# A change to a kernel

A Trainium2 kernel in Tile. Each change is traced through the code before it is run; then its result is given, and at the end why.

## The inputs

From the reference program:

~~~python
D_MODEL = 1024
BATCH = 1
SEQ = 1024
DEPTH = 1
GRID_W = 64
CTX_LEN = 256
N_MIXERS = 2
N_HY_LAYERS = (DEPTH + N_MIXERS - 1) // N_MIXERS
N_ML_LAYERS = DEPTH // N_MIXERS
EPS = 1e-6
SHORT_W = 3
HY_EMB_BANDS = 16
HY_EMB_DIM = 1 + 2 * HY_EMB_BANDS
HY_FILTER_WIDTH = 64
HY_MAX_DECAY = math.log(1e-2) / 0.3
HY_MIN_DECAY = math.log(1e-2) / 1.5
ML_INNER = 2 * D_MODEL
ML_HEADS = 4
ML_HEAD_DIM = ML_INNER // ML_HEADS
ML_QKV_BLOCK = 4
ML_N_BLOCKS = ML_INNER // ML_QKV_BLOCK
ML_CHUNK = 128
ML_NORM_EPS = 1e-5
FFN_HIDDEN = 2816
kernel_name = 'hyena_mlstm_prefix_dit'
~~~

The reference program's inputs, by name, type and shape:

~~~text
x: float32 [1, 1024, 1024]
c: float32 [1, 1024]
ctx: float32 [1, 256, 1024]
c_ctx: float32 [1024]
mod_w: float32 [1, 1024, 6144]
mod_b: float32 [1, 6144]
norm_g: float32 [1, 2, 1024]
final_g: float32 [1024]
hy_w_in: float32 [1, 1024, 3072]
hy_b_in: float32 [1, 3072]
hy_sc_w: float32 [1, 3, 3072]
hy_sc_b: float32 [1, 3072]
hy_f_w1: float32 [1, 33, 64]
hy_f_b1: float32 [1, 64]
hy_f_w2: float32 [1, 64, 64]
hy_f_b2: float32 [1, 64]
hy_f_w3: float32 [1, 64, 64]
hy_f_b3: float32 [1, 64]
hy_f_wout: float32 [1, 64, 2048]
hy_freq: float32 [1, 64]
hy_bias: float32 [1, 1024]
hy_w_out: float32 [1, 1024, 1024]
hy_b_out: float32 [1, 1024]
ml_w_in: float32 [0, 1024, 4096]
ml_conv_w: float32 [0, 3, 2048]
ml_conv_b: float32 [0, 2048]
ml_wq: float32 [0, 512, 4, 4]
ml_wk: float32 [0, 512, 4, 4]
ml_wv: float32 [0, 512, 4, 4]
ml_w_gate: float32 [0, 6144, 16]
ml_b_gate: float32 [0, 16]
ml_norm_w: float32 [0, 2048]
ml_skip: float32 [0, 2048]
ml_w_down: float32 [0, 2048, 1024]
ffn_w_up: float32 [1, 1024, 5632]
ffn_conv_w: float32 [1, 3, 3, 2816]
ffn_conv_b: float32 [1, 2816]
ffn_w_down: float32 [1, 2816, 1024]
~~~

## The kernel

This version passes the check below. Parts that the changes do not touch are left out, as marked.

~~~python
import math
from contextlib import ExitStack
import numpy as np
import concourse.bass as bass
import concourse.tile as tile
from concourse import mybir
from concourse._compat import with_exitstack
F32 = mybir.dt.float32
F32R = mybir.dt.float32r
AF = mybir.ActivationFunctionType
ALU = mybir.AluOpType
PSUM = bass.MemoryType.PSUM
DRAM = bass.MemoryType.DRAM
L = 1024
D = 1024
NF = 2048
FH = 2816
NHT = FH // 128
KT = D // 128
# ... lines 20 to 34 left out
    ("ks0", 4.5, 5.625, 7.875), ("mod4", 3.75, 4.875, 6.375), ("switch", 7, 7, 7),
    ("za0", 7.875, 8.125, 8.125), ("ks1", 7.5, 11.75, 17.125), ("zb0", 9, 13.125, 16.75),
    ("za1", 16, 16.125, 17.25), ("mod3", 17.625, 17.625, 18.75), ("zb1", 17.625, 19.625, 21.875),
    ("ga0", 17.875, 20, 22.375), ("ga1", 22.875, 22.875, 22.875),
]
class Kern:
    def __init__(self, ctx, tc, a):
# ... lines 42 to 57 stand in the diff
        self.wp = self.pool("wp", bufs=2)
# ... lines 59 to 64 stand in the diff
        with ExitStack() as s1:
            self.fp = s1.enter_context(tc.tile_pool(name="fp", bufs=2))
            s2 = s1.enter_context(ExitStack())
            self.sp = s2.enter_context(tc.tile_pool(name="sp", bufs=1))
            self.filter_loads()
            self.more_consts()
            self.first_loads()
# ... lines 72 to 75 left out
            self.wsplit(1)
            self.hT, self.q = {}, {}
            with tc.high_priority():
                self.first_norm(0)
            self.wsplit(2)
# ... lines 81 to 84 left out
            self.pads = [self.xtile(i, [128, L + 2], f"pad{i}") for i in range(2)]
            for p in self.pads:
                nc.vector.memset(p[:, 0:1], 0.0)
                nc.vector.memset(p[:, L + 1:L + 2], 0.0)
            self.main = self.main_gen()
            self.weave(s1, s2)
            self.qsplit(0, 4, 8)
            for cp in range(2, 4):
                self.opmm(0, 0, cp)
                self.qsplit(1, 4 * cp - 8, 4 * cp - 4)
# ... lines 95 to 101 stand in the diff
    def weave(self, s1, s2):
        def switch():
            s2.close()
            self.np_ = s1.enter_context(self.tc.tile_pool(name="np", bufs=1))
            yield 1
        nk, ns, nb = (16 + OFF[k][-1] for k in "ksb")
        na, ng = (8 + OFF[k][-1] for k in "ag")
        make = {
            "kern0": (nk, lambda: self.kern0), "mod2": (8, lambda: self.mod_gen(2, (6, 7))),
            "kern1": (nk, lambda: self.kern_gen(1)), "ks0": (ns, lambda: self.kspec_gen(0)),
            "mod4": (8, lambda: self.mod_gen(4, (7,))), "switch": (1, switch),
            "za0": (na, lambda: self.zfft_a(0)), "ks1": (ns, lambda: self.kspec_gen(1)),
            "zb0": (nb, lambda: self.zfft_b(0)), "za1": (na, lambda: self.zfft_a(1)),
            "mod3": (8, lambda: self.mod_gen(3, (2, 3))), "zb1": (nb, lambda: self.zfft_b(1)),
# ... lines 116 to 118 left out
        for i, (name, t0, tm, t1) in enumerate(PLAN):
            n = make[name][0]
            for k in range(n):
                f = 2 * (k + 1) / n
                ev.append((t0 + (tm - t0) * f if f < 1 else tm + (t1 - tm) * (f - 1), i, k, name))
        ev.sort()
        gens, m = {}, 0
        for t, _, k, name in ev:
            while m < 26 and m < t - 1e-9:
                next(self.main)
# ... lines 129 to 131 left out
            next(gens[name])
        for _ in self.main:
            pass
        for g in gens.values():
            assert next(g, None) is None
    def consts(self):
# ... lines 138 to 141 left out
        self.scl = cp.tile([128, KT], F32, name="scl")
        nc.scalar.activation(out=self.scl, in_=self.cvec, func=AF.Silu)
        self.mshift = {ch: cp.tile([128, KT], F32, name=f"mod{ch}") for ch in (0, 1, 3, 4)}
        self.invn = cp.tile([128, KT], F32, name="invn")
        dr = self.dr
        self.dk = dr.tile([16, 128, D], F32, name="dk")
        self.kd = dr.tile([16, 128, D], F32, name="kd")
# ... lines 149 to 154 stand in the diff
        eng.dma_start(out=t, in_=self.a[name])
        return t
    def more_consts(self):
        nc, a, cp = self.nc, self.a, self.cp
        self.ident = self.vec("eye", [128, 128], nc.scalar)
        self.modb = self.vec("mod_b", [128, 6, KT], nc.scalar)
        self.ng = self.vec("norm_g", [128, 2, KT], nc.scalar)
# ... lines 162 to 164 left out
        self.cw = self.vec("ffn_conv_w", [128, NHT, 9], nc.gpsimd)
        self.cb = self.vec("ffn_conv_b", [128, NHT], nc.gpsimd)
    def htile(self, k, th, hl, name, dt=F32R):
        return self.hp.tile([128, 512], dt, tag=f"h{hl}{k}_{th}", name=name)
    def ftile(self, tag, name, dt=F32, bufs=3):
        if tag in ("h", "l"):
            bufs = 4
        return self.fp.tile([128, 512], dt, tag=tag, name=name, bufs=bufs)
    def rp(self, name):
        return self.fp.tile([128, D], F32, tag="rp", name=name, bufs=4)
    def filter_loads(self):
        nc, a, sp = self.nc, self.a, self.sp
        fw = self.fp.tile([128, 512], F32, tag="az", name="fw", bufs=1)
        nc.vector.memset(fw, 0.0)
        self.fw = [fw[0:66 if i == 0 else 128, 128 * i:128 * i + 128] for i in range(3)]
        pos = self.rp("pos")
# ... lines 181 to 186 left out
        for i, n in ((1, "hy_f_w2"), (2, "hy_f_w3")):
            for h in range(2):
                pr = slice(64 * h, 64 * h + 64)
                nc.gpsimd.dma_start(out=self.fw[i][pr, pr], in_=a[n])
    def filter_late(self):
# ... lines 192 to 194 left out
        self.split(self.woh, self.wol, self.wo)
# ... lines 196 to 203 left out
    def filter_mlp(self):
# ... lines 205 to 215 left out
        nc.vector.tensor_scalar(out=fb, in0=fv[:, 0:3], scalar1=fv[:, 3:4], scalar2=None, op0=ALU.mult)
        cur = [self.pos[hf][0:66] for hf in range(2)]
        for ly, w in enumerate(self.fw):
            for hf in range(2):
                p = self.bank("ax", f"mlp{hf}{ly}")
                nc.tensor.matmul(out=p, lhsT=w, rhs=cur[hf], start=True, stop=True)
                pre = self.rp(f"pre{hf}{ly}")[:, 0:512]
                nc.scalar.activation(out=pre, in_=p, func=AF.Identity, scale=fv[:, 3:4], bias=fb[:, ly:ly + 1])
                n = self.ftile("o", f"n{hf}{ly}")
                nc.vector.tensor_scalar(out=n, in0=pre, scalar1=1.0 / (2 * math.pi), scalar2=MAGIC, op0=ALU.mult, op1=ALU.add)
                nc.vector.tensor_scalar(out=n, in0=n, scalar1=MAGIC, scalar2=None, op0=ALU.subtract)
                for c in (C1, C2):
                    nc.vector.scalar_tensor_tensor(out=pre, in0=n, scalar=-c, in1=pre, op0=ALU.mult, op1=ALU.add)
                nc.vector.tensor_scalar(out=pre, in0=pre, scalar1=PI_LO, scalar2=-PI_LO, op0=ALU.min, op1=ALU.max)
                h = self.ftile("t1", f"hs{hf}{ly}", bufs=2)
                nc.scalar.activation(out=h, in_=pre, func=AF.Sin)
                cur[hf] = h
        for hf in range(2):
            hv = cur[hf].rearrange("p (n i s) -> p n i s", n=8, i=16)
            for g in range(2):
                pr = slice(64 * g, 64 * g + 64)
                o = 64 * g + 32 * hf
                dh = self.s_h[pr, :, o:o + 32].rearrange("p i (n s) -> p n i s", n=8)
                dl = self.s_l[pr, :, o:o + 32].rearrange("p i (n s) -> p n i s", n=8)
                nc.scalar.activation(out=dh, in_=hv[pr], func=AF.Copy)
# ... lines 241 to 249 stand in the diff
            else:
                nc.vector.scalar_tensor_tensor(out=acc, in0=w, scalar=self.scl[:, kt:kt + 1], in1=acc, op0=ALU.mult, op1=ALU.add)
            if kt == KT - 1:
                if ch in (3, 4):
                    p = self.bank("ax", f"mv{ch}")
                    for j in range(KT):
                        nc.tensor.matmul(out=p[:, j:j + 1], lhsT=acc[:, j * 128:j * 128 + 128], rhs=self.ones[:, 0:1], start=True, stop=True)
                    self.mod_fin(ch, p)
                else:
                    self.mod_row(ch, acc)
            yield 1
    def mod_fin(self, ch, p):
        nc = self.nc
        t = self.mshift[ch]
        nc.vector.tensor_tensor(out=t, in0=p[:, 0:KT], in1=self.modb[:, ch], op=ALU.add)
        if ch in (1, 4):
# ... lines 266 to 280 stand in the diff
            nc.sync.dma_start(out=self.dg[0][:, hs], in_=o)
    def mods_start(self, ch, dv):
        nc = self.nc
        ps = [self.bank("mm", f"ms{ch}{h}") for h in range(2)]
        acc = [self.ftile("hl"[h], f"msa{ch}{h}") for h in range(2)]
        pe = [kt for kt in range(KT) if kt not in dv]
        def fold():
            for h in range(2):
                nc.vector.tensor_tensor(out=acc[h][0:1], in0=ps[h][0:1], in1=acc[h][0:1], op=ALU.add)
        for kt in range(KT):
            if kt == dv[-1] > pe[-1]:
                fold()
            for h in range(2):
                wv = self.msw[ch, kt, h]
                if kt == dv[0]:
                    nc.vector.tensor_scalar(out=acc[h], in0=wv, scalar1=self.scl[:, kt:kt + 1], scalar2=None, op0=ALU.mult)
                elif kt in dv:
                    nc.vector.scalar_tensor_tensor(out=acc[h], in0=wv, scalar=self.scl[:, kt:kt + 1], in1=acc[h], op0=ALU.mult, op1=ALU.add)
                else:
                    nc.tensor.matmul(out=ps[h][0:1], lhsT=self.scl[:, kt:kt + 1], rhs=wv, start=kt == pe[0], stop=kt == pe[-1])
        if pe[-1] > dv[-1]:
            fold()
        p = self.bank("ax", f"mv{ch}")
        for h in range(2):
            for j in range(4):
                js = slice(j * 128, j * 128 + 128)
                nc.tensor.matmul(out=p[:, h * 4 + j:h * 4 + j + 1], lhsT=acc[h][:, js], rhs=self.ones[:, 0:1], start=True, stop=True)
        self.mod_fin(ch, p)
    def rstd(self, ss, n, name):
        nc, cp = self.nc, self.cp
        v = cp.tile([128, n], F32, tag="rs_v", name=name + "v", bufs=2)
        nc.vector.tensor_scalar(out=v, in0=ss, scalar1=1.0 / D, scalar2=EPS, op0=ALU.mult, op1=ALU.add)
        r = cp.tile([128, n], F32, tag="rs_r", name=name + "r", bufs=2)
        nc.scalar.activation(out=r, in_=v, func=AF.Sqrt)
        nc.vector.reciprocal(out=r, in_=r)
        t = cp.tile([128, n], F32, tag="rs_t", name=name + "t", bufs=2)
        nc.vector.tensor_tensor(out=t, in0=r, in1=r, op=ALU.mult)
        nc.vector.tensor_tensor(out=t, in0=t, in1=v, op=ALU.mult)
        nc.vector.tensor_scalar(out=t, in0=t, scalar1=-0.5, scalar2=1.5, op0=ALU.mult, op1=ALU.add)
        nc.vector.tensor_tensor(out=r, in0=r, in1=t, op=ALU.mult)
        return r
    def norm_pre(self, xs, junk, name, mid=None):
        nc, cp = self.nc, self.cp
        ss = cp.tile([128, len(xs)], F32, tag="ss", name=name + "ss", bufs=2)
        for j, (x, _) in enumerate(xs):
            nc.scalar.activation(out=junk(), in_=x, func=AF.Square, accum_out=ss[:, j:j + 1])
        if mid:
            mid()
        r = self.rstd(ss, len(xs), name)
        for j, (x, xn) in enumerate(xs):
            if x is xn and int(name[2]) * 4 + j in XA:
                nc.scalar.activation(out=xn, in_=x, func=AF.Copy, scale=r[:, j:j + 1])
                continue
            nc.vector.tensor_scalar(out=xn, in0=x, scalar1=r[:, j:j + 1], scalar2=None, op0=ALU.mult)
    def norm_T(self, xs, g, sh, dst, tmpf, name):
        nc = self.nc
        for kt in range(KT):
            p = self.bank("ax", f"{name}p{kt}")
            for j, (_, xn) in enumerate(xs):
                nc.tensor.transpose(out=p[:, j * 128:j * 128 + 128], in_=xn[:, kt * 128:kt * 128 + 128], identity=self.ident)
            t = tmpf(f"{name}t{kt}")
            if kt % 2 == 0:
# ... lines 343 to 350 stand in the diff
        for t in range(8):
            xt = self.xtile(t, [128, D], f"xin{t}")
            self.xin.append(xt)
        self.msw = {}
        n = 0
        for step in ORDER:
            if step[0] == "w":
# ... lines 358 to 361 left out
            else:
                _, ch, k0, k1 = step
                for kt in range(k0, k1):
                    for h in range(2):
                        w = self.htile(n // 4, n % 4 // 2, "hl"[n % 2], f"mw{ch}_{kt}{h}", F32)
                        n += 1
                        c0 = ch * D + h * 512
                        nc.sync.dma_start(out=w, in_=a["mod_w"][kt * 128:kt * 128 + 128, c0:c0 + 512])
                        self.msw[ch, kt, h] = w
# ... lines 371 to 373 left out
    def first_pre(self, th):
        self.norm_pre([(x, x) for x in self.xin[th * 4:th * 4 + 4]], lambda: self.sp.tile([128, D], F32, tag="kacc", name="junk"), f"n1{th}")
    def first_norm(self, th):
        nc, a = self.nc, self.a
        xt = self.xin[th * 4:th * 4 + 4]
        def dst(kt):
            h = self.htile(kt, th, "h", f"hTh{kt}_{th}")
            l = self.htile(kt, th, "l", f"hTl{kt}_{th}")
            self.hT[kt, th] = (h, l)
            return h, l
        self.norm_T([(x, x) for x in xt], self.mshift[1], self.mshift[0], dst,
                    lambda n: self.rp(n)[:, 0:512], f"n1{th}")
# ... lines 386 to 395 left out
    def kern_gen(self, hf):
# ... lines 397 to 399 left out
        acc = self.kacc
        def s0(it, d):
# ... lines 402 to 407 left out
        def s1(it, d):
# ... lines 409 to 418 left out
            if i == 0:
# ... lines 420 to 425 left out
                pc = self.bank("ax", f"pc{hf}")
# ... lines 427 to 435 left out
        def m2(it, d):
            i, hf = it
            d["p2"] = p2 = self.bank("ax", f"ka{i}{hf}")
            self.mm3(p2, self.akh, self.akl, *d["hl"], True, True)
        def s3(it, d):
            i, hf = it
            o = self.ftile("o", f"ko{i}{hf}")
            nc.scalar.activation(out=o, in_=d["p2"], func=AF.Copy)
            nc.sync.dma_start(out=self.dk[:, i * 8:i * 8 + 8, hf * 512:hf * 512 + 512], in_=o)
        yield from self.pipe(list(zip(OFF["k"], (s0, s1, s2, m2, s3))), [(i, hf) for i in range(15, -1, -1)])
    def bmat(self, name, k2):
        b = self.fp.tile([128, 256], F32R, tag="bm", name=f"{name}{k2}", bufs=4)
        self.nc.gpsimd.dma_start(out=b, in_=self.a[name][k2])
        return b[:, 0:128], b[:, 128:256]
    def kspec_gen(self, hf):
        nc = self.nc
        cs = slice(hf * 512, hf * 512 + 512)
        pair = {}
        def ld(k2, d):
            if k2 % 2 == 0:
                pair[k2] = pair[k2 + 1] = r = self.rp(f"kr{k2}{hf}").rearrange("p (k c) -> p k c", k=2)
# ... lines 457 to 459 left out
        def s1(k2, d):
            h = self.ftile("h", f"krh{k2}{hf}", F32R)
            l = self.ftile("l", f"krl{k2}{hf}", F32R)
            self.split(h, l, pair[k2][:, k2 % 2])
            d["hl"] = h, l
        def m1(k2, d):
            d["p"] = p = self.bank("ax", f"ks{k2}{hf}")
            self.mm3(p, *d["bm"], *d["hl"], True, True)
        def s2(k2, d):
            o = self.ftile("o", f"kso{k2}{hf}")
            nc.scalar.activation(out=o, in_=d["p"], func=AF.Copy)
            nc.sync.dma_start(out=self.kd[k2, :, cs], in_=o)
        yield from self.pipe(list(zip(OFF["s"], (ld, lb, s1, m1, s2))), range(16))
    def wplan(self):
        a = self.a
        seq = []
        for ct in range(8):
            seq += [(f"in{8 + ct}", a["hy_w_in"][8 + ct], None), (f"in{16 + ct}", a["hy_w_in"][16 + ct], None)]
# ... lines 478 to 486 stand in the diff
        while len(self.wraw) < min(n, len(self.wseq)):
            name, src, cp = self.wseq[len(self.wraw)]
            raw = self.wp.tile([128, D], F32, tag="raw", name="wr" + name, bufs=2)
            nc.sync.dma_start(out=raw if cp is None else raw.rearrange("p (a b) -> p a b", a=2), in_=src)
            self.wraw.append(raw)
    def wsplit(self, n):
        nc = self.nc
        while len(self.wspl) < min(n, len(self.wseq)):
            i = len(self.wspl)
            self.wload(i + 1)
            name, _, cp = self.wseq[i]
            raw = self.wraw[i]
            if name in self.late:
                i = self.late[name]
                hl = tuple([self.htile(2 * i + b, 0, hl, f"w{hl}{name}{b}") for b in range(2)] for hl in "hl")
                for b in range(2):
                    self.split(hl[0][b], hl[1][b], raw[:, b * 512:b * 512 + 512])
                self.wspl.append(hl)
                continue
            h = self.wp.tile([128, D], F32R, tag="wh", name="wh" + name, bufs=2)
            l = self.wp.tile([128, D], F32R, tag="wl", name="wl" + name, bufs=2)
            if cp is None:
                self.split(h, l, raw)
            else:
                for b in range(2):
                    bs = slice(b * 512, b * 512 + 512)
                    sc = self.invn[:, 2 * cp + b:2 * cp + b + 1]
                    nc.scalar.activation(out=h[:, bs], in_=raw[:, bs], func=AF.Copy, scale=sc)
                    nc.vector.scalar_tensor_tensor(out=l[:, bs], in0=raw[:, bs], scalar=sc, in1=h[:, bs].bitcast(F32), op0=ALU.mult, op1=ALU.subtract)
            self.wspl.append((h, l))
    def wnext(self, name):
        i = self.wi
        self.wi += 1
        assert self.wseq[i][0] == name, (self.wseq[i][0], name)
        self.wsplit(i + 1)
        self.wload(i + 3)
        self.wsplit(i + 2)
        return self.wspl[i]
    def proj(self, name, tags=("mm", "mm")):
        return self.projs([name], tags)[0]
    def projs(self, names, tags=("mm", "mm")):
        w = [self.wnext(n) for n in names]
        ps = [[self.bank(tags[h], f"{n}p{h}") for h in range(2)] for n in names]
        for h in range(2):
            for kt in range(KT):
                ks = slice(kt * 128, kt * 128 + 128)
                rh, rl = self.hT[kt, h]
                for p, (wh, wl) in zip(ps, w):
                    self.mm3(p[h], wh[:, ks], wl[:, ks], rh, rl, kt == 0, kt == KT - 1)
        return ps
    def inproj(self, ct, out, ps=None):
        nc = self.nc
        ps = ps or self.proj(f"in{ct}")
        pad = self.pads[self.npad % 2]
# ... lines 541 to 548 left out
    def main_gen(self):
# ... lines 550 to 552 left out
        for ct in range(8):
            ps = self.projs([f"in{8 + ct}", f"in{16 + ct}"]) if ct == 0 else (None, None)
            x1 = self.xtile(2, [128, L], f"x1_{ct}")
# ... lines 556 to 579 left out
    def zfft_a(self, hf):
# ... lines 581 to 583 left out
        def s0(q, d):
# ... lines 585 to 672 left out
    def gate_gen(self, hf):
# ... lines 674 to 678 left out
        def s0(ip, d):
# ... lines 680 to 701 left out
        def s3(ip, d):
            pt = d["pt"]
            if hf == 1:
                if ip == 0:
                    self.y1 = [self.np_.tile([128, L], F32, tag=f"z{c}", name=f"y1_{c}") for c in range(4)]
                for c in range(4):
                    yv = self.y1[c].rearrange("p (n i r) -> p n i r", n=16, i=8)[:, :, ip]
                    nc.scalar.activation(out=yv, in_=pt[:, c * 128:c * 128 + 128].rearrange("p (r n) -> p n r", n=16), func=AF.Copy)
                return
            for c in range(4):
                xv = self.x0[hf * 4 + c].rearrange("p (n i r) -> p n i r", n=16, i=8)[:, :, ip]
                nc.vector.tensor_tensor(out=xv, in0=pt[:, c * 128:c * 128 + 128].rearrange("p (r n) -> p n r", n=16), in1=xv, op=ALU.mult)
        yield from self.pipe(list(zip(OFF["g"], (s0, s1, m1, s2, m2, s3))), range(8))
    def qsplit(self, th, c0, c1):
        nc, q = self.nc, self.q
        ts = slice(th * 512, th * 512 + 512)
        for ct in range(c0, c1):
            x = self.x0[ct][:, ts]
            if ct >= 4:
                nc.vector.tensor_tensor(out=x, in0=x, in1=self.y1[ct - 4][:, ts], op=ALU.mult)
            h = self.htile(ct, th, "h", f"qh{ct}_{th}")
            l = self.htile(ct, th, "l", f"ql{ct}_{th}")
            self.split(h, l, x)
            q[ct, th] = (h, l)
    def opmm(self, th, dh, cp):
        if cp == 0:
            self.ops = [self.bank("mm" if dh == 0 else "ax", f"op{th}{dh}{j}") for j in range(4)]
        wh, wl = self.wnext(f"o{th}{dh}{cp}")
        for b in range(2):
            ct = 2 * cp + b
            bs = slice(b * 512, b * 512 + 512)
            qh, ql = self.q[ct, th]
            for j in range(4):
                js = slice(j * 128, j * 128 + 128)
                self.mm3(self.ops[j], qh[:, js], ql[:, js], wh[:, bs], wl[:, bs], ct == 0, ct == KT - 1)
    def outproj(self):
        nc, a, op = self.nc, self.a, self.op
        g1 = op.tile([128, D], F32, tag="bc0", name="g1")
        nc.sync.dma_start(out=g1, in_=self.dg[0])
        g1b = op.tile([128, D], F32, tag="bc1", name="g1b")
# ... lines 742 to 748 stand in the diff
                t = th * 4 + j
                nc.sync.dma_start(out=x1[j], in_=a["x"][t * 128:t * 128 + 128])
                nc.vector.tensor_tensor(out=x1[j], in0=x1[j], in1=g1b, op=ALU.add)
            def evac(j, dh):
                ds = slice(dh * 512, dh * 512 + 512)
                t = op.tile([128, 512], F32, tag="ot", name=f"ot{th}{dh}{j}", bufs=2)
                nc.vector.tensor_tensor(out=t, in0=ps[j], in1=g1[:, ds], op=ALU.mult)
                nc.vector.tensor_tensor(out=x1[j][:, ds], in0=x1[j][:, ds], in1=t, op=ALU.add)
# ... lines 757 to 759 left out
                    load(cp)
            ps = self.ops
            for cp in range(4):
                self.opmm(th, 1, cp)
                if th == 0:
                    load(cp)
                evac(cp, 0)
# ... lines 767 to 824 stand in the diff
            th, kt = divmod(len(self.uspl), NHT)
            ur = self.op.tile([128, 512], F32, tag="nt", name=f"ur{th}{kt}", bufs=2)
            nc.sync.dma_start(out=ur, in_=self.du[kt, :, th * 512:th * 512 + 512])
            h = self.htile(kt % 8, 1, "h", f"uh{th}{kt}")
# ... lines 829 to 842 stand in the diff
                js = slice(j * 128, j * 128 + 128)
                for dh in dhs:
                    for kt, uh, ul, wh, wl in kts:
# ... lines 846 to 851 stand in the diff
                self.usplit(th * NHT + kt + 3)
                uh, ul = self.uspl[th * NHT + kt]
                group.append((kt, uh, ul, wh, wl))
                if (th and kt == 0) or kt >= NHT - LAST:
                    continue
                if kt == 0:
                    for dh in (1, 0):
# ... lines 859 to 864 left out
            if th == 0:
                self.wsplit(self.wi + 2)
            for j in range(4):
                mms(j, group)
                self.finish(th, j, ps[j], g2, fg)
    late = {}
    def finish(self, th, j, ps, g2, fg):
        nc, op = self.nc, self.op
        n = f"{th}{j}"
        t = th * 4 + j
        y = op.tile([128, D], F32, tag=f"xn{j % 2}", name="y" + n)
        ss = op.tile([128, 2], F32, tag="ss2", name="ssf" + n, bufs=2)
        jk = op.tile([128, D], F32, tag="junk", name="jk" + n)
        halves = [slice(0, 512), slice(512, 1024)]
        last = th == 1 and j >= 2
        yf = y
        if last and j == 3:
            yf = op.tile([128, D], F32, tag="macc", name="yf")
        for dh, ds in enumerate(halves):
            nc.vector.tensor_tensor(out=y[:, ds], in0=ps[dh], in1=g2[:, ds], op=ALU.mult)
            nc.vector.tensor_tensor(out=y[:, ds], in0=y[:, ds], in1=self.x1[t][:, ds], op=ALU.add)
            nc.scalar.activation(out=jk[:, ds], in_=y[:, ds], func=AF.Square, accum_out=ss[:, dh:dh + 1])
            if last:
                nc.vector.tensor_tensor(out=yf[:, ds], in0=y[:, ds], in1=fg[:, ds], op=ALU.mult)
        s1 = op.tile([128, 1], F32, tag="ss1", name="sst" + n, bufs=2)
        nc.vector.tensor_tensor(out=s1, in0=ss[:, 0:1], in1=ss[:, 1:2], op=ALU.add)
        r = self.rstd(s1, 1, "rf" + n)
        o = op.tile([128, D], F32, tag=f"xn{2 + j % 2}", name="of" + n)
        dst = self.a["out"][t * 128:t * 128 + 128]
        if last:
            for dh, ds in enumerate(halves):
                if j == 3 and dh == 0:
                    nc.vector.tensor_scalar(out=o[:, ds], in0=yf[:, ds], scalar1=r, scalar2=None, op0=ALU.mult)
                else:
                    nc.scalar.activation(out=o[:, ds], in_=yf[:, ds], func=AF.Copy, scale=r)
                nc.sync.dma_start(out=dst[:, ds], in_=o[:, ds])
        else:
            nc.vector.scalar_tensor_tensor(out=o, in0=y, scalar=r, in1=fg, op0=ALU.mult, op1=ALU.mult)
            nc.sync.dma_start(out=dst, in_=o)
# ... lines 904 to 909 left out
def _hilo(x):
    hi = _r12(x)
    lo = _r12(x - hi)
    return hi.astype(np.float32), lo.astype(np.float32)
def _constants():
    p = np.arange(128)
    n2, n1s = p // 4, p % 4
    A = np.zeros((128, 128))
# ... lines 918 to 929 left out
    B = np.zeros((16, 128, 128))
    Bi = np.zeros((16, 128, 128))
    for k2 in range(1, 16):
        th = 2 * np.pi * ((n1[:, None] * (k2 + 32 * k1)[None, :]) % NF) / NF
# ... lines 934 to 944 left out
    th = 2 * np.pi * ((n1[:, None] * k[None, :]) % NF) / NF
# ... lines 946 to 978 left out
    time = 4 * i[None, :] + n1s[:, None] + 64 * n2[:, None]
    tt = np.where(time < L, time, NF - time)
# ... lines 981 to 985 left out
    bh, bl = _hilo(B)
# ... lines 987 to 1046 left out
~~~

## The check

Each version is built for the chip and then run in the instruction-level simulator with its race detector on. The run must end, and the outputs must be finite and agree with the reference within bounds. A version can fail by a data race, a semaphore race, a deadlock, NaN or inf, wrong values, a read of memory that it has not written, or a refusal by the build. The simulator fills memory that was never written with NaN and refuses most reads of bytes that still belong to an earlier tile. Tile gives a tile its slot at its first write; tiles of one tag take their slots in the order in which the code first writes them, while other ready work may be reordered; a deadlock over slots is found when the kernel is built.

## Change 1, to the kernel above

~~~diff
--- before.py
+++ after.py
@@ -42,16 +42,17 @@
         self.ctx, self.tc, self.nc, self.a = ctx, tc, tc.nc, a
     def pool(self, name, **kw):
         return self.ctx.enter_context(self.tc.tile_pool(name=name, **kw))
-    def mm3(self, out, lh, ll, rh, rl, start, stop):
+    def mm3(self, out, lh, ll, rh, rl, start, stop, **kw):
         mm = self.nc.tensor.matmul
-        mm(out=out, lhsT=lh, rhs=rh, start=start, stop=False)
-        mm(out=out, lhsT=lh, rhs=rl, start=False, stop=False)
-        mm(out=out, lhsT=ll, rhs=rh, start=False, stop=stop)
+        mm(out=out, lhsT=lh, rhs=rh, start=start, stop=False, **kw)
+        mm(out=out, lhsT=lh, rhs=rl, start=False, stop=False, **kw)
+        mm(out=out, lhsT=ll, rhs=rh, start=False, stop=stop, **kw)
     def split(self, hi, lo, src):
         self.nc.scalar.activation(out=hi, in_=src, func=AF.Copy)
         self.nc.vector.tensor_tensor(out=lo, in0=src, in1=hi.bitcast(F32), op=ALU.subtract)
     def bank(self, tag, name):
-        return self.ps.tile([128, 512], F32, tag=tag, name=name, bufs=4)
+        pool = self.ps if tag == "mm" else self.pa
+        return pool.tile([128, 512], F32, tag=tag, name=name, bufs=4)
     def run(self):
         nc, a, tc = self.nc, self.a, self.tc
         self.cp = self.pool("cp", bufs=1)
@@ -59,6 +60,8 @@
         self.hp = self.pool("hp", bufs=1)
         self.xp = self.pool("xp", bufs=1)
         self.ps = self.pool("ps", bufs=4, space=PSUM)
+        self.pas = self.ctx.enter_context(ExitStack())
+        self.pa = self.pas.enter_context(self.tc.tile_pool(name="pa", bufs=4, space=PSUM))
         self.dr = self.pool("dr", bufs=1, space=DRAM)
         self.consts()
         self.wplan()
@@ -95,7 +98,11 @@
         self.fp = None
         self.op = self.pool("op", bufs=1)
         self.outproj()
-        self.ffn_up()
+        with ExitStack() as s:
+            self.pas.close()
+            self.pc = s.enter_context(tc.tile_pool(name="pc", bufs=2, space=PSUM))
+            self.ffn_up()
+        self.pa = self.pool("pa2", bufs=4, space=PSUM)
         self.ffn_down()
     def xtile(self, i, shape, name):
         return self.xp.tile(shape, F32, tag=f"x{i}", name=name)
@@ -149,6 +156,7 @@
         self.dz = [dr.tile([16, 128, 512], F32, name=f"dz{h}") for h in range(2)]
         self.dd = [dr.tile([16, 128, 512], F32, name=f"dd{h}") for h in range(2)]
         self.du = dr.tile([NHT, 128, L], F32, name="du")
+        self.dx = dr.tile([8, 128, D], F32, name="dx")
         self.dg = [dr.tile([128, D], F32, name=f"dg{i}") for i in range(2)]
     def vec(self, name, shape, eng):
         t = self.cp.tile(shape, F32, name="v_" + name)
@@ -241,9 +249,9 @@
                 nc.vector.tensor_tensor(out=dl, in0=hv[pr], in1=dh.bitcast(F32), op=ALU.subtract)
     def mod_gen(self, ch, tags):
         nc, a = self.nc, self.a
-        acc = self.rp(f"macc{ch}") if self.fp else self.op.tile([128, D], F32, tag="macc", name=f"macc{ch}")
+        acc = self.rp(f"macc{ch}") if self.fp else self.op.tile([128, D], F32, tag="bc0", name=f"macc{ch}")
         for kt in range(KT):
-            w = self.op.tile([128, D], F32, tag="junk", name=f"mw{ch}_{kt}") if ch == 5 else self.xtile(tags[kt % len(tags)], [128, D], f"mw{ch}_{kt}")
+            w = self.op.tile([128, D], F32, tag="bc1", name=f"mw{ch}_{kt}") if ch == 5 else self.xtile(tags[kt % len(tags)], [128, D], f"mw{ch}_{kt}")
             nc.sync.dma_start(out=w, in_=a["mod_w"][kt * 128:kt * 128 + 128, ch * D:ch * D + D])
             if kt == 0:
                 nc.vector.tensor_scalar(out=acc, in0=w, scalar1=self.scl[:, 0:1], scalar2=None, op0=ALU.mult)
@@ -266,15 +274,16 @@
             nc.vector.scalar_tensor_tensor(out=t, in0=t, scalar=1.0, in1=self.ng[:, ch // 4], op0=ALU.add, op1=ALU.mult)
     def mod_row(self, ch, acc):
         nc = self.nc
-        b = self.rp(f"mrow{ch}") if self.fp else self.op.tile([128, D], F32, tag="junk", name=f"mrow{ch}")
+        b = self.rp(f"mrow{ch}") if self.fp else self.op.tile([128, D], F32, tag="bc1", name=f"mrow{ch}")
         nc.sync.dma_start(out=b[0:1], in_=self.a["mod_b_row"][:, ch * D:ch * D + D])
         nc.vector.tensor_tensor(out=acc[0:1], in0=acc[0:1], in1=b[0:1], op=ALU.add)
         for h in range(2):
             hs = slice(h * 512, h * 512 + 512)
-            p = self.bank("ax", f"mr{ch}{h}")
+            p = self.bank("mm" if ch == 5 else "ax", f"mr{ch}{h}")
             nc.tensor.matmul(out=p, lhsT=self.ones, rhs=acc[:, hs], start=True, stop=True)
             if ch == 5:
-                nc.scalar.activation(out=self.g2[:, hs], in_=p, func=AF.Copy)
+                nc.scalar.activation(out=acc[:, hs], in_=p, func=AF.Copy)
+                self.g2 = acc
                 continue
             o = self.ftile("o", f"mro{ch}{h}")
             nc.scalar.activation(out=o, in_=p, func=AF.Copy)
@@ -343,8 +352,9 @@
                 nc.scalar.activation(out=t, in_=p, func=AF.Identity, scale=g[:, kt:kt + 1], bias=sh[:, kt:kt + 1])
             else:
                 nc.vector.tensor_scalar(out=t, in0=p, scalar1=g[:, kt:kt + 1], scalar2=sh[:, kt:kt + 1], op0=ALU.mult, op1=ALU.add)
-            h, l = dst(kt)
-            self.split(h, l, t)
+            hl = dst(kt)
+            if hl:
+                self.split(*hl, t)
     def first_loads(self):
         nc, a = self.nc, self.a
         self.xin = []
@@ -478,9 +488,6 @@
         seq += [(f"in{ct}", a["hy_w_in"][ct], None) for ct in range(8)]
         wo = a["hy_w_out"].rearrange("(j a p) d -> j p a d", a=2, p=128)
         seq += [(f"o{th}{dh}{cp}", wo[cp][:, :, dh * 512:dh * 512 + 512], cp) for th in range(2) for dh in range(2) for cp in range(4)]
-        for t in range(NHT):
-            seq += [(f"ug{t}", a["ffn_w_up"][NHT + t], None), (f"ua{t}", a["ffn_w_up"][t], None)]
-        seq += [(f"d{th}{kt}", a["ffn_w_down"][kt * 128:kt * 128 + 128], None) for th in range(2) for kt in range(NHT)]
         self.wseq, self.wraw, self.wspl, self.wi, self.uspl = seq, [], [], 0, []
     def wload(self, n):
         nc = self.nc
@@ -742,7 +749,6 @@
         nc.sync.dma_start(out=g1b, in_=a["hy_b_out"].broadcast_to([128, D]))
         nc.vector.tensor_tensor(out=g1b, in0=g1b, in1=g1, op=ALU.mult)
         self.x1 = [self.xtile(t, [128, D], f"x1o_{t}") for t in range(8)]
-        h2T = {}
         for th in range(2):
             x1 = self.x1[th * 4:th * 4 + 4]
             def load(j):
@@ -767,58 +773,153 @@
             ps = self.ops
             for j in range(4):
                 evac(j, 1)
-            def dst(kt):
-                if th == 0:
-                    h = op.tile([128, 512], F32R, tag=f"h2h{kt}", name=f"h2h{kt}_0")
-                    l = op.tile([128, 512], F32R, tag=f"h2l{kt}", name=f"h2l{kt}_0")
-                else:
-                    h = self.htile(kt, 0, "h", f"h2h{kt}_1")
-                    l = self.htile(kt, 0, "l", f"h2l{kt}_1")
-                h2T[kt, th] = (h, l)
-                return h, l
+            for j in range(4):
+                nc.sync.dma_start(out=self.dx[th * 4 + j], in_=x1[j])
             xn = [op.tile([128, D], F32, tag=f"xn{j}", name=f"xn{th}{j}") for j in range(4)]
             xs = [(x1[j], xn[j]) for j in range(4)]
-            self.norm_pre(xs, lambda: op.tile([128, D], F32, tag="junk", name="junk2"), f"n2{th}",
-                          (lambda: self.wsplit(self.wi + 2)) if th else None)
-            self.norm_T(xs, self.mshift[4], self.mshift[3], dst,
-                        lambda n: op.tile([128, 512], F32, tag="nt", name=n, bufs=2), f"n2{th}")
-        self.hT = h2T
+            self.norm_pre(xs, lambda: op.tile([128, D], F32, tag="junk", name="junk2"), f"n2{th}")
+            if th == 0:
+                self.braw = [self.xtile(j, [128, 2, 512], f"braw{j}") for j in range(4)]
+                self.B = {}
+            else:
+                t = [op.tile([128, 2, 512], F32, tag=f"bc{j}", name=f"b12_{j}") for j in range(2)]
+                self.b12 = [t[j // 2][:, j % 2] for j in range(4)]
+            self.norm_T(xs, self.mshift[4], self.mshift[3], self.b0 if th == 0 else self.b1, self.braw0 if th == 0 else self.braw1, f"n2{th}")
+    def braw0(self, name):
+        kt = int(name[-1])
+        return self.braw[kt % 4][:, kt // 4]
+    def braw1(self, name):
+        kt = int(name[-1])
+        if kt < 4:
+            return self.b12[kt]
+        self.b22 = self.op.tile([128, 512], F32, tag="nt", name=name, bufs=2)
+        return self.b22
+    def b0(self, kt):
+        h, l = (self.op.tile([128, 512], F32R, tag=f"h2{x}{kt}", name=f"b{x}{kt}") for x in "hl")
+        self.B[("11", "21")[kt // 4], kt % 4] = (h, l)
+        return h, l
+    def b1(self, kt):
+        nc, j = self.nc, kt % 4
+        r, b12 = self.braw[j], self.b12[j]
+        def put(which, out, in0, in1, k, th):
+            nc.vector.tensor_tensor(out=out, in0=in0, in1=in1, op=ALU.subtract)
+            h, l = (self.htile(k, th, x, f"t{which}{x}{j}") for x in "hl")
+            self.split(h, l, out)
+            self.B[f"T{which}", j] = (h, l)
+        if kt < 4:
+            put(1, r[:, 0], b12, r[:, 0], j, 0)
+            return None
+        hl = self.xp.tile([128, 2, 512], F32R, tag=f"x{kt}", name=f"b22hl{j}")
+        self.B["22", j] = (hl[:, 0], hl[:, 1])
+        self.split(hl[:, 0], hl[:, 1], self.b22)
+        put(2, r[:, 0], self.b22, r[:, 0], 4 + j, 0)
+        put(3, b12, self.b22, b12, j, 1)
+        put(4, r[:, 1], r[:, 1], r[:, 0], 4 + j, 1)
+        return None
+    def up_load(self, b):
+        if b >= NHT:
+            return
+        raws = []
+        for n, i in (("g", NHT + b), ("a", b)):
+            r = self.wp.tile([128, D], F32, tag="raw", name=f"wru{n}{b}", bufs=2)
+            self.nc.sync.dma_start(out=r, in_=self.a["ffn_w_up"][i])
+            raws.append(r)
+        self.upraw[b] = raws
+    def up_prep(self, b):
+        nc, op = self.nc, self.op
+        if b >= NHT:
+            return
+        self.up_load(b)
+        g, a = self.upraw.pop(b)
+        lo, hi = slice(0, 512), slice(512, 1024)
+        A = {}
+        def hl(which, h, l, src, eng):
+            nc.scalar.activation(out=h, in_=src, func=AF.Copy)
+            eng.tensor_tensor(out=l, in0=src, in1=h.bitcast(F32), op=ALU.subtract)
+            for i, w in enumerate(which):
+                A[w] = h[:, i * 512:i * 512 + 512], l[:, i * 512:i * 512 + 512]
+        gh = self.wp.tile([128, D], F32R, tag="wh", name=f"gh{b}", bufs=2)
+        gl = self.wp.tile([128, D], F32R, tag="wl", name=f"gl{b}", bufs=2)
+        hl(("A11", "A12"), gh, gl, g, nc.vector)
+        s12 = self.xtile(2, [128, D], f"s12_{b}")
+        s43 = self.xtile(3, [128, D], f"s43_{b}")
+        tt = nc.gpsimd.tensor_tensor
+        tt(out=s12[:, lo], in0=a[:, lo], in1=a[:, hi], op=ALU.add)
+        tt(out=s12[:, hi], in0=s12[:, lo], in1=g[:, lo], op=ALU.subtract)
+        tt(out=s43[:, hi], in0=g[:, lo], in1=a[:, lo], op=ALU.subtract)
+        tt(out=s43[:, lo], in0=g[:, hi], in1=s12[:, hi], op=ALU.subtract)
+        h, l = (op.tile([128, D], F32R, tag=f"xn{i}", name=f"s12{x}{b}") for i, x in enumerate("hl"))
+        hl(("S1", "S2"), h, l, s12, nc.vector)
+        h, l = (op.tile([128, D], F32R, tag=f"xn{2 + i}", name=f"s43{x}{b}") for i, x in enumerate("hl"))
+        hl(("S4", "S3"), h, l, s43, nc.gpsimd)
+        h, l = (op.tile([128, 512], F32R, tag=t, name=f"a22{x}{b}", bufs=2) for t, x in (("ot", "h"), ("nt", "l")))
+        hl(("A22",), h, l, a[:, hi], nc.gpsimd)
+        self.A[b] = A
+    def up_mm(self, b, out, wa, wb, start, stop):
+        ah, al = self.A[b][wa]
+        for j in range(4):
+            js = slice(j * 128, j * 128 + 128)
+            bh, bl = self.B[wb, j]
+            self.mm3(out, ah[:, js], al[:, js], bh, bl, start and j == 0, stop and j == 3, skip_group_check=not start)
     def ffn_up(self):
-        nc, a, op = self.nc, self.a, self.op
+        nc, op = self.nc, self.op
         pads = [op.tile([128, 18, 66], F32, name=f"fpad{i}", tag=f"fpad{i}") for i in range(2)]
         for p in pads:
             nc.gpsimd.memset(p, 0.0)
-        self.g2 = op.tile([128, D], F32, tag="bc0", name="g2")
+        self.upraw, self.A = {}, {}
+        s0, tail = {}, {}
         mods = self.mod_gen(5, None)
-        for t in range(NHT):
-            next(mods, None)
-            if t == NHT - 1:
-                self.usplit(2)
-            if t == 0:
-                g, aa = self.projs(["ug0", "ua0"])
-            else:
-                g = self.proj(f"ug{t}")
-            pad = pads[t % 2]
-            acc = op.tile([128, L], F32, tag=f"xn{t % 2}", name=f"facc{t}")
-            for h in range(2):
-                nc.scalar.activation(out=pad[:, 1 + 8 * h:9 + 8 * h, 1:65], in_=g[h].rearrange("p (r c) -> p r c", r=8), func=AF.Copy)
-            for h in range(2):
-                nc.scalar.activation(out=acc[:, h * 512:h * 512 + 512], in_=g[h], func=AF.Identity, scale=self.cw[:, t, 4:5], bias=self.cb[:, t:t + 1])
-            if t:
-                aa = self.proj(f"ua{t}", ("mm", "mm") if t == NHT - 1 else ("ax", "ax"))
-            av = acc.rearrange("p (r c) -> p r c", r=16)
-            for dy in range(3):
-                for dx in range(3):
-                    if dy == 1 and dx == 1:
+        self.up_prep(0)
+        for b in range(NHT + 1):
+            if b < NHT:
+                self.up_prep(b + 1)
+                if b == NHT - 1:
+                    self.down_plan()
+                    self.wsplit(self.wi + 2)
+                    self.usplit(2)
+                s0[b] = self.bank("mm", f"s0_{b}")
+                self.up_mm(b, s0[b], "A11", "11", True, True)
+                x = self.bank("mm", f"ux{b}")
+                nc.scalar.activation(out=x, in_=s0[b], func=AF.Copy)
+            if b:
+                self.up_mm(b - 1, s0[b - 1], "A22", "T4", False, True)
+                tail.pop(b - 1)()
+            if b == NHT:
+                break
+            pad = pads[b % 2]
+            pv = pad[:, 1:17, 1:65]
+            z = self.bank("mm", f"uz{b}")
+            pu = op.tile([128, 2, 512], F32, tag="junk", name=f"pu{b}")
+            p5, u2 = pu[:, 0], pu[:, 1]
+            at = op.tile([128, D], F32, tag="macc", name=f"at{b}") if b % 2 else self.xtile(1, [128, D], f"at{b}")
+            self.up_mm(b, z, "S1", "T1", True, True)
+            nc.scalar.activation(out=p5, in_=z, func=AF.Copy)
+            self.up_mm(b, s0[b], "S2", "T2", False, True)
+            nc.scalar.activation(out=u2, in_=s0[b], func=AF.Copy)
+            self.up_mm(b, x, "A12", "21", False, True)
+            nc.scalar.activation(out=pad[:, 1:9, 1:65], in_=x.rearrange("p (r c) -> p r c", r=8), func=AF.Copy)
+            self.up_mm(b, z, "S4", "22", False, True)
+            nc.vector.tensor_tensor(out=pad[:, 9:17, 1:65], in0=z.rearrange("p (r c) -> p r c", r=8), in1=u2.rearrange("p (r c) -> p r c", r=8), op=ALU.add)
+            self.up_mm(b, s0[b], "S3", "T3", False, True)
+            nc.vector.tensor_tensor(out=at[:, 512:1024], in0=s0[b], in1=p5, op=ALU.add)
+            def finish(b=b, pad=pad, pv=pv, at=at):
+                nc.scalar.activation(out=at[:, 0:512], in_=s0.pop(b), func=AF.Copy)
+                acc = self.pc.tile([128, L], F32, tag="acc", name=f"facc{b}", bufs=2)
+                av = acc.rearrange("p (r c) -> p r c", r=16)
+                nc.scalar.activation(out=av, in_=pv, func=AF.Identity, scale=self.cw[:, b, 4:5], bias=self.cb[:, b:b + 1])
+                for i in range(9):
+                    if i == 4:
                         continue
-                    i = dy * 3 + dx
-                    nc.vector.scalar_tensor_tensor(out=av, in0=pad[:, dy:dy + 16, dx:dx + 64], scalar=self.cw[:, t, i:i + 1], in1=av, op0=ALU.mult, op1=ALU.add)
-            s = op.tile([128, L], F32, tag=f"xn{2 + t % 2}", name=f"fs{t}")
-            nc.scalar.activation(out=s, in_=acc, func=AF.Silu)
-            for h in range(2):
-                hs = slice(h * 512, h * 512 + 512)
-                nc.vector.tensor_tensor(out=s[:, hs], in0=aa[h], in1=s[:, hs], op=ALU.mult)
-            nc.sync.dma_start(out=self.du[t], in_=s)
+                    dy, dx = divmod(i, 3)
+                    nc.vector.scalar_tensor_tensor(out=av, in0=pad[:, dy:dy + 16, dx:dx + 64], scalar=self.cw[:, b, i:i + 1], in1=av, op0=ALU.mult, op1=ALU.add)
+                s = self.xtile(0, [128, L], f"fs{b}")
+                nc.scalar.activation(out=s, in_=acc, func=AF.Silu)
+                nc.vector.tensor_tensor(out=s, in0=at, in1=s, op=ALU.mult)
+                nc.sync.dma_start(out=self.du[b], in_=s)
+                self.A.pop(b)
+            tail[b] = finish
+            if b >= 2:
+                next(mods, None)
     def usplit(self, n):
         nc = self.nc
         while len(self.uspl) < min(n, 2 * NHT):
@@ -829,14 +930,19 @@
             l = self.htile(kt % 8, 1, "l", f"ul{th}{kt}")
             self.split(h, l, ur)
             self.uspl.append((h, l))
+    def down_plan(self):
+        a = self.a
+        LAST = 4
+        for i in range(2 * LAST):
+            self.late[f"d{i // LAST}{NHT - LAST + i % LAST}"] = i % LAST
+        self.wseq += [(f"d{th}{kt}", a["ffn_w_down"][kt * 128:kt * 128 + 128], None) for th in range(2) for kt in range(NHT)]
     def ffn_down(self):
         nc, a, op = self.nc, self.a, self.op
         g2 = self.g2
+        self.x1 = [self.xtile(t, [128, D], f"x1r_{t}") for t in range(8)]
         fg = op.tile([128, D], F32, tag="bc1", name="fg")
         nc.sync.dma_start(out=fg, in_=a["final_g"].broadcast_to([128, D]))
         LAST = 4
-        for i in range(2 * LAST):
-            self.late[f"d{i // LAST}{NHT - LAST + i % LAST}"] = i % LAST
         for th in range(2):
             ps = [[self.bank("mm" if dh == 0 else "ax", f"dn{th}{j}{dh}") for dh in range(2)] for j in range(4)]
             def mms(j, kts, dhs=(0, 1)):
@@ -846,6 +952,9 @@
                         self.mm3(ps[j][dh], uh[:, js], ul[:, js], wh[dh], wl[dh], kt == 0, kt == NHT - 1)
             group = []
             for kt in range(NHT):
+                if 10 <= kt < 14:
+                    t = th * 4 + kt - 10
+                    nc.sync.dma_start(out=self.x1[t], in_=self.dx[t])
                 wh, wl = self.wnext(f"d{th}{kt}")
                 if not isinstance(wh, list):
                     wh, wl = ([w[:, dh * 512:dh * 512 + 512] for dh in range(2)] for w in (wh, wl))
~~~

### Trace

1. Hunks in order.
 - `mm3` forwards `**kw`; `bank` sends tag "mm" to `ps` and every other tag to the new PSUM pool `pa`.
 - `run`: `pa` lives in the stack `pas`, closed before `ffn_up`; `pc` (2 buffers) takes its place, then `pa2`.
 - New DRAM tile `dx`.
 - `mod_gen`/`mod_row` for ch 5: tags bc0 and bc1, banks "mm", `self.g2 = acc`.
 - `norm_T`: `dst` may return None.
 - `wplan` loses the up and down entries; `down_plan` adds the down entries later.
 - `outproj`: x1 is saved to `dx`; `b0`/`b1` build B and T blocks on tags h2*, h*, x0..x7, bc0, bc1, nt.
 - `up_load`, `up_prep`, `up_mm` and a new `ffn_up`: seven products per block; tags raw, wh, wl, x0..x3, xn0..3, ot, nt, junk, macc.
 - `ffn_down`: x1 is reloaded from `dx`.

2. PSUM space. "mm" is 4 x 2 KiB and "ax" is 4 x 2 KiB, which fills 16 KiB. During `ffn_up`, `pc` holds two [128,1024] F32 tiles at 4 KiB each, so 8 + 8 = 16 KiB. `pa2` returns 4 banks after `pc` closes. No "ax" request falls inside `ffn_up`: ch 5 takes `"mm" if ch == 5`. The space fits.

3. Is the algebra right? A11 = g lo, A12 = g hi, A21 = a lo, A22 = a hi. `s12` gives S1 = A21+A22 and S2 = S1-A11. `s43` gives S3 = A11-A21 (hi) and S4 = A12-S2 (lo), matching `("S4", "S3")`.
 In `b1`: put(1) gives T1 = B12-B11, put(2) gives T2 = B22-T1, put(3) gives T3 = B22-B12, put(4) gives T4 = B21-T2.
 Outputs: x = P1+A12·B21 = C11. z+u2 = P5+S4·B22+P1+P6 = C12. s0+p5 after S3·T3 = C22. s0 plus A22·T4 = C21, the plus sign agreeing with T4's reversed sign. C11 and C12 are gate halves and go to pad rows 1-8 and 9-16; C21 and C22 go to `at` lo and hi. All four match.

4. Are in-place blocks read before being overwritten? For j=0: kt=0 writes `b12[0]`, then put(1) overwrites r[:,0] (B11, already split by `b0`). At kt=4, put(2) reads T1 from r[:,0], put(3) overwrites b12 after put(1) read it, and put(4) reads B21 in r[:,1] and T2 in r[:,0]. `braw0` filled both halves in th 0 (kt 0..3 lo, 4..7 hi). Each comes from the name it expects.

5. Slots of those tiles. `braw{j}` takes x0..x3, after x1o_0..3 were last read by the `dx` DMA and `norm_pre`. `b22hl` takes x4..x7 after the same for th 1. b12 on bc0/bc1 follows `evac(j, 1)`'s use of g1; g1b serves only `load`. T tiles take tags 0..7 of th 0 and 1 once; q tiles there end with `opmm`. No tile holding a tag is read again after its replacement begins.

6. Riskiest access: `activation(out=x, in_=s0[b])` into PSUM followed by `up_mm(b, x, "A12", "21", False, True)`. Does the matmul add or overwrite? The Trainium skill's PSUM page says engine writes neither set nor clear the bits, and that a matmul without `first_mm` accumulates on engine-written data where the bit is set. Every "mm" bank was last covered 128 x 512 by `opmm` with dh 0, later by s0, z, x or the full `mr5` matmul. A starting matmul there clears the bank and sets all 512 columns again, so no narrow start leaves clear columns. The narrow `ps[h][0:1]` writes in `mods_start` come long before. The bit is set for each x, so it adds. The group check is waived by `skip_group_check=not start`.

7. "mm" slots, by hand. b=0: s0_0, ux0, uz0 take three banks. b=1: s0_1 takes the fourth and ux1 needs one; x0 and z0 are free after the pad writes of b=0. A22 of b=0 ends s0_0, its tail copies it, and uz1 follows. b=9: the eighth `next(mods)` asks for two banks while s0_9 alone must stay live. b=22: only A22(21) and the tail. Slots come from free ones at first write, and no holder's last access needs a waiting tile, so no cycle forms.

8. Single-buffer tags written one block ahead. `up_prep(b + 1)` writes s12h on xn0 before `up_mm(b, ..., "S1")` and "S2" in the code. Could that block? The write waits for the slot until S2 of b is read; those matmuls depend only on block b's tiles and banks, so they are ready work that can be scheduled meanwhile. xn2/xn3 likewise wait on S3 and S4. ot and nt have 2: a22 of b+2 waits for A22(b), which needs T4 and s0[b] only. raw is freed by the splits and sums of the same prep; wh/wl of b+1 take the slots of b-1, all consumed.

9. The prefetch at b=21. `wsplit(self.wi + 2)` splits d00 and d01: d00 takes gh20's slot, d01 waits for A12(21). `usplit(2)`: ur00 waits for nt (a22l20, freed by A22(20) a few lines later). uh00 takes tag hh0_1, held by T3 j=0 until `up_mm(b, s0[b], "S3", "T3", ...)` at b=21. ur01 takes a22l21's slot or ur00's. Does any awaited matmul depend on a blocked tile? A22(20), A12(21), S3(21) and A22(21) use only tiles already prepared, and no later tile of up's tags queues behind ur or d. It is a wait, not a cycle. `late` and the down names are set by `down_plan` before this, and wi equals the length of the o-plan, so the `wnext` assertion holds.

10. Operands. `tt` on GpSimd touches only SBUF tiles, as do the S4/S3 and A22 low parts. Vector additions take one PSUM input each: z with u2, s0 with p5, av with pad. PSUM writes (`x`, `av`) are F32. `acc` spans two banks for ScalarE and VectorE only; the skill's advanced page allows reading several banks in one instruction.

11. Reused buffers in the tail. pad b%2 is rewritten at b after tail(b-2) ran in iteration b-1. `at` alternates between macc and x1. junk `pu` is consumed within b. fs on x0 and du follow the product. `self.A.pop(b)` comes after the last A22 use.

12. ch 5. `acc` on bc0 begins at b=2, after b12's last read; it finishes at b=9. Half 0 is overwritten after its own matmul, and half 1's matmul reads other columns. g2 exists before `ffn_down` reads it. `fg` on bc1 follows the mrow5 read.

13. `ffn_down`. x1r_t loads at kt 10..13 with t = th*4 + kt - 10, before `finish` at kt's end; `dx[t]` was written for all eight t. x4..x7 are free once B22 is last read at b=21.

14. Precision: each sum is formed in F32 and split in hi/lo again, so the extra cancellation stays near F32 rounding.

15. Weighing. No fault was found. The riskiest access is the accumulation onto ScalarE's x, closed by the earlier full-bank matmuls having set the bits; second is the reliance on delayed slots at b=21, closed by step 9. Left-out lines that might ask `ps` directly for "ax" cannot be judged. The forecast is a pass.

Verdict before the run: it passes the check (chance of passing: 80 in 100).

### Result

The version passed the check. It also gave the right result on a Trainium2 chip.

## Why change 1 passed

A near version deadlocked:

~~~text
DeadlockException: Deadlock detected!
Tile mr50_9658 (needed by I-9659, InstMatmult from kernel.py::283) is waiting for a slot of tag 'ax' of pool 'pa2' (bufs=4); all of that tag's slots are held by dn001_9303, dn011_9305, dn021_9307, dn031_9309.
Tile whd12_10270 (needed by I-10272, InstActivation from kernel.py::51) is waiting for a slot of tag 'wh' of pool 'wp' (bufs=2); all of that tag's slots are held by whd10_10046, whd11_10056.
Tile wrd14_10328 (needed by I-10329, InstDMACopy from kernel.py::496) is waiting for a slot of tag 'raw' of pool 'wp' (bufs=2); all of that tag's slots are held by wrd12_10260, wrd13_10268.
[cut]
~~~

From that version to this one (the hunks that bear on the fault; 2 others are left out):

~~~diff
--- before.py
+++ after.py
@@ -250,7 +250,7 @@
     def mod_gen(self, ch, tags):
         nc, a = self.nc, self.a
-        acc = self.rp(f"macc{ch}") if self.fp else self.op.tile([128, D], F32, tag="macc", name=f"macc{ch}")
+        acc = self.rp(f"macc{ch}") if self.fp else self.op.tile([128, D], F32, tag="bc0", name=f"macc{ch}")
         for kt in range(KT):
-            w = self.op.tile([128, D], F32, tag="junk", name=f"mw{ch}_{kt}") if ch == 5 else self.xtile(tags[kt % len(tags)], [128, D], f"mw{ch}_{kt}")
+            w = self.op.tile([128, D], F32, tag="bc1", name=f"mw{ch}_{kt}") if ch == 5 else self.xtile(tags[kt % len(tags)], [128, D], f"mw{ch}_{kt}")
             nc.sync.dma_start(out=w, in_=a["mod_w"][kt * 128:kt * 128 + 128, ch * D:ch * D + D])
             if kt == 0:
@@ -275,13 +275,14 @@
     def mod_row(self, ch, acc):
         nc = self.nc
-        b = self.rp(f"mrow{ch}") if self.fp else self.op.tile([128, D], F32, tag="junk", name=f"mrow{ch}")
+        b = self.rp(f"mrow{ch}") if self.fp else self.op.tile([128, D], F32, tag="bc1", name=f"mrow{ch}")
         nc.sync.dma_start(out=b[0:1], in_=self.a["mod_b_row"][:, ch * D:ch * D + D])
         nc.vector.tensor_tensor(out=acc[0:1], in0=acc[0:1], in1=b[0:1], op=ALU.add)
         for h in range(2):
             hs = slice(h * 512, h * 512 + 512)
-            p = self.bank("ax", f"mr{ch}{h}")
+            p = self.bank("mm" if ch == 5 else "ax", f"mr{ch}{h}")
             nc.tensor.matmul(out=p, lhsT=self.ones, rhs=acc[:, hs], start=True, stop=True)
             if ch == 5:
-                nc.scalar.activation(out=self.g2[:, hs], in_=p, func=AF.Copy)
+                nc.scalar.activation(out=acc[:, hs], in_=p, func=AF.Copy)
+                self.g2 = acc
                 continue
             o = self.ftile("o", f"mro{ch}{h}")
@@ -868,4 +869,5 @@
         self.upraw, self.A = {}, {}
         s0, tail = {}, {}
+        mods = self.mod_gen(5, None)
         self.up_prep(0)
         for b in range(NHT + 1):
@@ -917,4 +919,6 @@
                 self.A.pop(b)
             tail[b] = finish
+            if b >= 2:
+                next(mods, None)
     def usplit(self, n):
         nc = self.nc
@@ -935,6 +939,5 @@
     def ffn_down(self):
         nc, a, op = self.nc, self.a, self.op
-        g2 = self.g2 = op.tile([128, D], F32, tag="bc0", name="g2")
-        mods = self.mod_gen(5, None)
+        g2 = self.g2
         self.x1 = [self.xtile(t, [128, D], f"x1r_{t}") for t in range(8)]
         fg = op.tile([128, D], F32, tag="bc1", name="fg")
@@ -950,6 +953,4 @@
             group = []
             for kt in range(NHT):
-                if th == 0 and kt >= 2:
-                    next(mods, None)
                 if 10 <= kt < 14:
                     t = th * 4 + kt - 10
~~~

The easiest break was the gate row of chunk 5, which `finish` needs as `g2`. In the near version `mods` advanced inside `ffn_down`, from `kt >= 2`, so `mod_row` came at `kt` 9 and asked for tag "ax". All four "ax" slots of `pa2` were by then held by `dn001`, `dn011`, `dn021` and `dn031`, which the message names as holders while `mr50` waits. Those accumulators are released only after `finish` reads them, and `finish` multiplies by `g2`, which the copies out of `mr50` and `mr51` had to write. The code closes the cycle. The waits of `whd12` and `wrd14` are likely consequences.

The passing version runs `mods` in `ffn_up`, where `if b >= 2:` places the eighth `next(mods, None)` at `b` = 9. `self.bank("mm" if ch == 5 else "ax", ...)` takes a bank from `ps`, since `pa` is closed there. At that point `ux9` and `uz9` can be freed by reads that do not need `g2`; only `s0_9` must stay, so both halves find slots. `g2 = self.g2` is then finished before `ffn_down` allocates its banks.

The rule comes from the message and the code: a slot is freed only after its holder's last use, read or write, here the read in `finish`. `skip_group_check=not start` was added as well; its effect alone is not run.

The trace in hindsight. Steps 2, 7 and 12 decided it: no "ax" request inside `ffn_up`, two "mm" banks for the gate at `b` = 9, and `g2` complete before `ffn_down`. Step 15 ranked the accumulation onto `x` above this bank request, and the near version's message concerns only slots.

Step 9 is false in "wi equals the length of the o-plan": the o entries number 16, while the plan before `down_plan` has 16 + 8 + 16 = 40, and `wi` must stand at 40.

The pass settles the slot order at `b` = 21 and the sums of step 14 for this test. The chip run agrees on the result. Step 15's remark on left-out "ax" requests rested on unprinted lines; the build settles that no such request blocked.

To carry over. When a side computation is moved beside matmul accumulators that fill every slot of a PSUM tag, check whether its own bank has that tag and whether the accumulators' last reader needs its result.
